# A change to a kernel

A Trainium2 kernel in Tile. Each change is traced through the code before it is run; then its result is given, and at the end why.

## The inputs

From the reference program:

~~~python
D_MODEL = 2048
BATCH = 1
SEQ = 256
DEPTH = 2
GRID_W = 64
POOL_WINDOWS = (2, 4, 8, 16)
POOL_GROUPS = 4
POOL_GROUP_W = D_MODEL // 16
POOL_W = POOL_GROUPS * POOL_GROUP_W
ATT_HEAD_DIM = 128
ATT_HEADS = (D_MODEL - POOL_W) // ATT_HEAD_DIM
ATT_KV_HEADS = 4
ATT_GROUP = ATT_HEADS // ATT_KV_HEADS
Q_W = ATT_HEADS * ATT_HEAD_DIM
KV_W = ATT_KV_HEADS * ATT_HEAD_DIM
Q_BLOCK = 128
ROPE_THETA = 10000.0
AB_IN_W = POOL_W + Q_W + 2 * KV_W
AB_OUT_W = POOL_W + Q_W
MLSTM_HEADS = 8
MLSTM_HEAD_DIM = D_MODEL // MLSTM_HEADS
MLSTM_W = MLSTM_HEADS * MLSTM_HEAD_DIM
MLSTM_CHUNK = 64
C_IN_W = 4 * MLSTM_W + 4 * MLSTM_HEADS
FORGET_BIAS = 3.0
D_FF = 5632
CONV_WIDTH = 3
NORM_EPS = 1e-6
kernel_name = "hybrid_pool_gqa_mlstm_convffn_encoder"
_drawn_inputs = setup_inputs
def setup_inputs(seed: int = 0) -> dict:
    key = jax.random.key(seed)
    ks = jax.random.split(key, 20)
    n_even = (DEPTH + 1) // 2
    n_odd = DEPTH // 2
    f32 = jnp.float32
    def dense(k, shape, fan_in):
        return jax.random.normal(k, shape, f32) * (fan_in ** -0.5)
    def gain(k, shape):
        return 1.0 + 0.02 * jax.random.normal(k, shape, f32)
    x = jax.random.normal(ks[0], (BATCH, SEQ, D_MODEL), f32)
    norm_mix = gain(ks[1], (DEPTH, D_MODEL))
    norm_ffn = gain(ks[2], (DEPTH, D_MODEL))
    w_in_ab = dense(ks[3], (n_even, D_MODEL, AB_IN_W), D_MODEL)
    pool_w = dense(ks[4], (n_even, POOL_GROUPS, POOL_GROUP_W, POOL_GROUP_W), POOL_GROUP_W)
    pool_scale = gain(ks[5], (n_even, POOL_W))
    q_norm = gain(ks[6], (n_even, ATT_HEAD_DIM))
    k_norm = gain(ks[7], (n_even, ATT_HEAD_DIM))
    w_out_ab = dense(ks[8], (n_even, AB_OUT_W, D_MODEL), AB_OUT_W)
    w_in_c = dense(ks[9], (n_odd, D_MODEL, C_IN_W), D_MODEL)
    gate_base = jnp.array([0.0, FORGET_BIAS, 0.0, FORGET_BIAS], f32)[None, :, None]
    b_gate_c = (gate_base + 0.1 * jax.random.normal(ks[10], (n_odd, 4, MLSTM_HEADS), f32)).reshape(
        n_odd, 4 * MLSTM_HEADS
    )
    h_norm_c = gain(ks[11], (n_odd, MLSTM_W))
    w_out_c = dense(ks[12], (n_odd, MLSTM_W, D_MODEL), MLSTM_W)
    w_up = dense(ks[13], (DEPTH, D_MODEL, 2 * D_FF), D_MODEL)
    conv_w = dense(ks[14], (DEPTH, CONV_WIDTH, 2 * D_FF), CONV_WIDTH)
    conv_b = 0.02 * jax.random.normal(ks[15], (DEPTH, 2 * D_FF), f32)
    w_down = dense(ks[16], (DEPTH, D_FF, D_MODEL), D_FF)
    return {
        "x": x,
        "norm_mix": norm_mix,
        "norm_ffn": norm_ffn,
        "w_in_ab": w_in_ab,
        "pool_w": pool_w,
        "pool_scale": pool_scale,
        "q_norm": q_norm,
        "k_norm": k_norm,
        "w_out_ab": w_out_ab,
        "w_in_c": w_in_c,
        "b_gate_c": b_gate_c,
        "h_norm_c": h_norm_c,
        "w_out_c": w_out_c,
        "w_up": w_up,
        "conv_w": conv_w,
        "conv_b": conv_b,
        "w_down": w_down,
    }
def setup_inputs(seed=0):
    import zlib
    import numpy as np
    out = dict(_drawn_inputs(seed))
    spreads = {}
    factors = {'pool_scale': 4.151,
     'q_norm': 8.0,
     'k_norm': 8.0,
     'h_norm_c': 23.05,
     'norm_ffn': 3.138,
     'conv_b': 3.208}
    for name, (base, spread) in spreads.items():
        noise = np.random.default_rng([zlib.crc32(name.encode()), seed]).standard_normal(out[name].shape)
        drawn = base * np.exp(spread * noise) if base else spread * noise
        out[name] = jnp.asarray(drawn.astype(out[name].dtype))
    for name, factor in factors.items():
        out[name] = (out[name] * factor).astype(out[name].dtype)
    return out
~~~

## The kernel

This version passes the check below. Parts that the changes do not touch are left out, as marked.

~~~python
from contextlib import ExitStack
import numpy as np
import concourse.bass as bass
import concourse.tile as tile
from concourse import mybir
from concourse._compat import with_exitstack
F32 = mybir.dt.float32
F32R = mybir.dt.float32r
AF = mybir.ActivationFunctionType
ALU = mybir.AluOpType
AX = mybir.AxisListType
PSUM = bass.MemoryType.PSUM
P = 128
D = 2048
S = 256
KT = D // P
# ... lines 17 to 19 left out
HD = 128
# ... lines 21 to 26 left out
DFF = 5632
FT = DFF // P
FCH = [4, 8, 8, 8, 8, 8]
CH = 8
NEG = -1.0e30
NGATE = 96 + 8
# ... lines 33 to 40 left out
C_PSC = C_CONV + 2 * 88 * 4
# ... lines 42 to 44 left out
A_COS = A_QN + 512
# ... lines 46 to 48 left out
M_MSK = 0
# ... lines 50 to 71 left out
class Stream:
# ... lines 73 to 85 left out
    def load(self, pieces=1):
# ... lines 87 to 94 left out
        if pair and got[0][0] == got[1][0] == "half" and got[0][1] is got[1][1] and got[0][2] == 0:
            sync.dma_start(self.raw.both(j), got[0][1].rearrange("p (a n) -> p a n", a=2))
        else:
            for k, e in enumerate(got):
                w, kind, src = self.raw.at(j + k), e[0], e[1]
                if kind == "half":
# ... lines 101 to 125 left out
        pin, sync, add = self.tc.keep_in_program_order, self.nc.sync, self.nc.gpsimd
# ... lines 127 to 161 left out
    def split(self, then=None):
# ... lines 163 to 171 left out
        if pair:
            w, hl = self.raw.both(self.w[i][0]), self.hls.both(j)
            self.nc.scalar.copy(hl[:, :, 0], w)
            self.nc.vector.tensor_sub(hl[:, :, 1], w, hl[:, :, 0].bitcast(F32))
        else:
            w, hl = self.raw.at(self.w[i][0]), self.hls.at(j)
            for c in range(0, width, n):
                (self.nc.vector.tensor_copy if i + c == 0 else self.nc.scalar.copy)(
# ... lines 180 to 211 left out
    def add(self, gen, delay=0.0):
# ... lines 213 to 242 left out
def trunk(ctx: ExitStack, tc: tile.TileContext, gx, xT, xn, call, catt, cml, weights, make, out):
# ... lines 244 to 253 left out
    sm1 = pool("small1", 1)
# ... lines 255 to 283 left out
    def rsqrt(ss, n, scale, name):
        t = smp.tile([P, n], F32, tag=f"rv{n}", name=f"rv_{name}")
        v.tensor_scalar(t, ss, scale, EPS, ALU.mult, ALU.add)
# ... lines 287 to 291 left out
        v.tensor_scalar(e, e, -0.5, 1.5, ALU.mult, ALU.add)
# ... lines 293 to 298 left out
    wps = psp.tile([P, 512], F32, tag="ps", name="wps")
    wact = smp.tile([P, 8], F32, tag="qss", name="wact")
    a.activation(wact, mhalf, AF.Copy)
    for i in range(WARM):
        pe.matmul(wps[:, :256], warm[:, :P], warm, start=True, stop=True, skip_group_check=True)
    class Norm:
        def __init__(self, n):
# ... lines 306 to 308 left out
            self.blocks, self.R, self.rcol = 0, None, None
# ... lines 310 to 315 left out
        def block(self, b):
            for k in (4 * b, 4 * b + 2):
                tr = psp.tile([P, 2, S], F32, tag="ps", name=f"xt{self.n}_{k}")
                for j in range(2):
                    for t in range(2):
                        c = (k + j) * P
                        pe.transpose(tr[:, j, t * P : t * P + P], x[:, t, c : c + P], ident)
                for j in range(2):
                    self.parts(k + j, tr[:, j])
# ... lines 325 to 330 left out
        def high(self, j, src, gn):
            a.activation(self.xx[:, j, 0, :], src, AF.Copy, scale=gn)
        def low(self, j, src, gn):
            v.scalar_tensor_tensor(
                self.xx[:, j, 1, :], src, gn,
                self.xx[:, j, 0, :].bitcast(F32), ALU.mult, ALU.subtract)
        def squares(self, b):
            for t in range(2):
                sq = sm1.tile([P, 512], F32, tag="sq", name=f"sq{self.n}_{b}{t}")
                a.activation(sq, x[:, t, b * 512 : b * 512 + 512], AF.Square, accum_out=self.ss[:, t, b : b + 1])
        def finish(self):
# ... lines 342 to 347 left out
            if n % 2 == 0:
                rr = dram.tile([2, P], F32, tag="rr", name=f"rr{n}")
                g.dma_start(rr.rearrange("t p -> p t"), self.rcol)
                R = sm1.tile([P, S], F32, tag="R", name=f"R{n}")
                g.dma_start(R.rearrange("p (t q) -> p t q", t=2), rr.unsqueeze(0).to_broadcast([P, 2, P]))
                self.R = R
                return
            dg = sm1.tile([P, 2 * P + 16], F32, tag="dg", name=f"dg{n}")[:, : 2 * P]
# ... lines 356 to 359 left out
            pr = psp.tile([P, 512], F32, tag="ps", name=f"npr{n}")
            mm(pr[:, 0:S], ones, dg.rearrange("p a b -> p (a b)"), True, True)
            R = sm1.tile([P, S], F32, tag="R", name=f"R{n}")
            v.tensor_copy(R, pr[:, 0:S])
            self.R = R
    def stat_group(act, kts, name):
        ps = mmp.tile([P, 2, 2, S], F32, tag="mm", name=name)
# ... lines 367 to 398 left out
        ps = mmp.tile([P, 2, 512 if width > 256 else width], F32, tag="mm", name=name)
# ... lines 400 to 417 left out
    def gather(tp, ps, name):
        tb = tp.tile([P, 2, S], F32, tag="tb", name=f"tb_{name}")
        a.copy(tb, ps[:, :, 1, :])
        v.tensor_add(tb, ps[:, :, 0, :], tb)
        return tb
    def bc(ap, n):
        return ap.unsqueeze(1).to_broadcast([ap.shape[0], n, ap.shape[1]])
    def residual(ps, b, eng=None):
# ... lines 426 to 428 left out
    def out_proj(cat, norm, name, parts, ready):
        pss = [mmp.tile([P, 2, 512], F32, tag="mm", name=f"op{name}_{i}") for i in range(2)]
# ... lines 431 to 434 left out
        for b in range(NB):
            if b >= 2:
                ps = mmp.tile([P, 2, 512], F32, tag="mm", name=f"op{name}_{b}")
# ... lines 438 to 441 left out
            norm.add(b)
    def attention_layer(norm, nxt):
        with ExitStack() as es:
            def lp(name, bufs):
                return es.enter_context(tc.tile_pool(name=name, bufs=bufs, reuse_waits="tile"))
            kp, tp, t1p = lp("att_c", 1), lp("att_t", 2), lp("att_1", 1)
# ... lines 448 to 451 left out
            def block(ps, ti, dst, name):
                rot = tp.tile([P, 2, 512], F32, tag="rot", name=f"rot_{name}")
                ss = smp.tile([P, 8], F32, tag="qss", name=f"qss_{name}")
                sq = sm1.tile([P, 512], F32, tag="sq", name=f"hsq_{name}")[:, :P]
                for t in range(2):
                    for h in range(4):
                        a.activation(sq, ps[:, t, h * P : h * P + P], AF.Square,
                                     accum_out=ss[:, 4 * t + h : 4 * t + h + 1])
                for t in range(2):
# ... lines 461 to 467 left out
                    v.tensor_mul(rot[:, t, :].rearrange("p (h d) -> p h d", h=4),
                                 ps[:, t, :].rearrange("p (h d) -> p h d", h=4), bc(tab[:, ti, t], 4))
                    v.tensor_add(rot[:, t, :], rot[:, t, :], t2)
                yield 9.5
                def scales():
                    s3 = ss.rearrange("p (t h) -> p t h", t=2)
                    rc = norm.rcol.unsqueeze(2).to_broadcast([P, 2, 4])
                    for _ in range(2):
# ... lines 476 to 481 left out
                if name == "k":
                    yield from wv.wait(lambda: norm.blocks == NB)
                    fin = norm.finish()
# ... lines 485 to 491 left out
                for h2 in range(2):
                    if name != "k":
                        yield from wv.take("qt")
                    tr = psp.tile([P, 2, S], F32, tag="ps", name=f"tr_{name}{h2}")
                    for h in range(2):
                        for t in range(2):
                            c = (2 * h2 + h) * P
                            pe.transpose(tr[:, h, t * P : t * P + P], rot[:, t, c : c + P], ident)
                    d = dst(h2)
                    a.copy(d[:, 0], tr)
                    v.tensor_sub(d[:, 1], tr, d[:, 0].bitcast(F32))
# ... lines 503 to 508 left out
            def head(h, qt, hh, kt, vt, rq):
                yield from wv.take("pr")
                kv = h // GROUP
                sc = psp.tile([P, 2, S], F32, tag="ps", name=f"sc{h}")
# ... lines 513 to 521 left out
                v.scalar_tensor_tensor(mx, mx, -1.0, sl, ALU.mult, ALU.mult)
                pr = tp.tile([P, 2, S], F32, tag="pr", name=f"pr{h}")
                sm = smp.tile([P, 2], F32, tag="sm", name=f"sm{h}")
                for t in range(2):
                    a.activation(pr[:, t, :], sc[:, t, :], AF.Exp, bias=mx[:, t : t + 1], scale=sl[:, t : t + 1],
                                 accum_out=sm[:, t : t + 1])
                v.reciprocal(sm, sm)
                for t in range(2):
                    a.activation(pr[:, t, :], pr[:, t, :], AF.Copy, scale=sm[:, t : t + 1])
# ... lines 531 to 535 left out
                tr = psp.tile([P, 2, S], F32, tag="ps", name=f"ptr{h}")
                for s_ in range(2):
                    for t in range(2):
                        pe.transpose(tr[:, s_, t * P : t * P + P], pr[:, t, s_ * P : s_ * P + P], ident)
                pt = tp.tile([P, 2, 2, S], F32R, tag="pt", name=f"pt{h}")
                a.copy(pt[:, 0], tr)
                v.tensor_sub(pt[:, 1], tr, pt[:, 0].bitcast(F32))
# ... lines 543 to 545 left out
                ov = psp.tile([P, 2, S], F32, tag="ps", name=f"ov{h}")
                for s_ in range(2):
                    v_h = vt[:, 0, s_, kv * P : kv * P + P]
                    v_l = vt[:, 1, s_, kv * P : kv * P + P]
                    mm(ov[:, 0, :], v_h, pt[:, 0, s_, :], s_ == 0, False)
                    mm(ov[:, 0, :], v_h, pt[:, 1, s_, :], False, False)
                    mm(ov[:, 0, :], v_l, pt[:, 0, s_, :], False, s_ == 1)
                c = cat(4 + h)
                a.copy(c[:, 0, :], ov[:, 0, :])
                v.tensor_sub(c[:, 1, :], ov[:, 0, :], c[:, 0, :].bitcast(F32))
                done.add(h)
            def xx(k):
                return norm.xx[:, k]
            def ahead(k):
                if k + 3 < KT:
                    norm.parts(k + 2, a_x[:, k + 2])
                    norm.parts(k + 3, a_x[:, k + 3])
            def x_in(b):
                nc.sync.dma_start(x[:, :, b * 512 : b * 512 + 512], xn[:, :, b * 512 : b * 512 + 512])
            def squares(k):
                if k < 4:
                    x_in(k // 2 + 2)
                if 2 <= k < 10:
                    norm.squares(k // 2 - 1)
                if k == 8:
                    norm.blocks = NB
                if k == 10:
                    nc.sync.dma_start(cst[:, C_CONV:], call[:, C_CONV:])
            def tables(k):
# ... lines 575 to 579 left out
                if k == 14:
                    for i in range(4):
                        gn = kc[:, A_QN + i * P : A_QN + (i + 1) * P]
                        tr = kc[:, A_COS + (i % 2) * 2 * P : A_COS + (i % 2 + 1) * 2 * P]
                        v.tensor_mul(tab[:, i], tr.rearrange("p (t d) -> p t d", t=2), bc(gn, 2))
# ... lines 585 to 589 left out
            def q_block(ps, qb, gap):
                yield from wv.wait(lambda: qb == 0 or f"q{qb - 1}" in done)
                qt = []
                def dst(i):
                    qt.append(tp.tile([P, 2, 2, S], F32R, tag="qt", name=f"qt{qb}{i}"))
# ... lines 595 to 602 left out
            def pool_group(ps, g2):
                if g2 == 0:
                    pw = tp.tile([P, 4, P], F32, tag="rot", name="pw")
                    a.dma_start(pw.rearrange("p g d -> p (g d)"), catt[:, A_PW : A_PW + 512])
                    inv = tp.tile([P, 4, S], F32, tag="rot", name="inv")
# ... lines 608 to 610 left out
                u = gather(tp, ps, f"pool{g2}")
                v.tensor_mul(u, u, bc(norm.R, 2))
                yield 0.6
                pad = tp.tile([P, 2, S + 16], F32, tag="q0", name=f"pad{g2}")
                for j in range(2):
# ... lines 616 to 623 left out
                    while n < w:
                        nx = t1p.tile([P, S + 16], F32, tag=(f"w{j}", f"qt2{j}")[n.bit_length() % 2],
                                      name=f"w{gi}_{n}")
# ... lines 627 to 634 left out
                py = psp.tile([P, 2, S], F32, tag="ps", name=f"py{g2}")
                for j in range(2):
                    mm(py[:, j, :], pw[:, 2 * g2 + j, :], pad[:, j, :S], True, True)
                for j in range(2):
                    c = cat(2 * g2 + j)
                    scale = cst[:, C_PSC + 2 * g2 + j : C_PSC + 2 * g2 + j + 1]
                    a.activation(c[:, 0, :], py[:, j, :], AF.Copy, scale=scale)
                    v.scalar_tensor_tensor(c[:, 1, :], py[:, j, :], scale, c[:, 0, :].bitcast(F32),
                                           ALU.mult, ALU.subtract)
                done.add(f"pool{g2}")
            kc = tp.tile([P, A_PW], F32, tag="rot", name="katt")
            g.tensor_copy(gcol, gx0[:, :NG])
            srcs = [(j, gx0[:, NG + j * S : NG + j * S + S], gx0[:, j : j + 1]) for j in range(2)]
            norm.high(*srcs[0])
            def then(j):
                norm.low(*srcs[j])
                if j == 0:
                    norm.high(*srcs[1])
# ... lines 653 to 664 left out
            vf = tp.tile([P, 2, 512], F32, tag="rot", name="vf")
            for t in range(2):
                a.activation(vf[:, t, :], ps[:, t, :], AF.Copy, scale=norm.rcol[:, t : t + 1])
            a.copy(vt[:, 0], vf)
# ... lines 669 to 682 left out
    def mlstm_layer(norm, nxt):
        with ExitStack() as es:
            def lp(name, bufs):
                return es.enter_context(tc.tile_pool(name=name, bufs=bufs, reuse_waits="tile"))
            kp, tp, t1p = lp("ml_c", 1), lp("ml_t", 2), lp("ml_1", 1)
# ... lines 688 to 692 left out
            def xx(k):
                return norm.at(k)
# ... lines 695 to 697 left out
            def gates(ps):
                gn = t1p.tile([P, 2, P], F32, tag="arg", name="gn")
                g.memset(gn, 0.0)
                for t in range(2):
                    a.activation(gn[:, t].rearrange("p (c h) -> p c h", c=4)[:, :, :MH],
                                 ps[:, t, MD : MD + 32].rearrange("p (c h) -> p c h", c=4),
                                 AF.Copy, scale=norm.rcol[:, t : t + 1])
                yield 3.0
                tr = psp.tile([P, S], F32, tag="ps", name="gtr")[:NGATE]
                for t in range(2):
                    pe.transpose(tr[:, t * P : t * P + P], gn[:, t, :NGATE], ident)
                pre = kp.tile([NGATE, S], F32, tag="pre", name="pre")
                v.tensor_scalar_add(pre, tr, kc[:NGATE, M_BG : M_BG + 1])
                ra = t1p.tile([40, 4, S], F32, tag="og", name="rows_a")
                rb = t1p.tile([40, 4, S], F32, tag="at", name="rows_b")
                la, le, ll, B, gg, M, E, on = (r[:, j, :] for r in (ra, rb) for j in range(4))
                f = gg
                a.copy(f, pre[64:104, :])
                a.activation(la, f, AF.Abs)
                a.activation(le, la, AF.Exp, scale=-1.0)
                a.activation(le, le, AF.Ln, bias=1.0)
# ... lines 719 to 722 left out
                v.tensor_tensor_scan(B[0:8], on[0:8], ll[0:8], 0.0, ALU.mult, ALU.add)
                v.tensor_tensor_scan(B[32:40, ::-1], on[32:40], ll[32:40, ::-1], 0.0, ALU.mult, ALU.add)
# ... lines 725 to 728 left out
                a.activation(E, E, AF.Exp, scale=-1.0)
# ... lines 730 to 733 left out
                cols = psp.tile([P, 2, 2, 40], F32, tag="ps", name="cols")
# ... lines 735 to 745 left out
            def scaled(ps, name, scale):
                u = gather(tp, ps, name)
                v.scalar_tensor_tensor(u, u, scale, bc(norm.R, 2), ALU.mult, ALU.mult)
                r = tp.tile([P, 2, 2, S], F32R, tag=name[0] + "hl", name=f"hl_{name}")
                a.copy(r[:, 0], u)
# ... lines 751 to 756 left out
            up = kc[:, M_MSK + 2 * P : M_MSK + 3 * P]
            masks = [low, upz, zlow, up]
            def head(h, q, kk, vt, hh):
# ... lines 760 to 771 left out
                qk = psp.tile([P, 2, S], F32, tag="ps", name=f"qk{h}")
# ... lines 773 to 779 left out
                for i, (t, d, c, n, o) in enumerate(blocks):
                    v.scalar_tensor_tensor(arg[:, o : o + n], qk[:, t, c : c + n], 1.0, arg[:, o : o + n],
                                           ALU.mult, ALU.mult, accum_out=den[:, i : i + 1])
                r = smp.tile([P, 4], F32, tag="denr", name=f"denr{h}")
                v.scalar_tensor_tensor(r, den, -1.0, den, ALU.mult, ALU.max)
# ... lines 785 to 788 left out
                v.scalar_tensor_tensor(A[:, 0, 0:P], arg[:, 0:P], r[:, 0:1], A[:, 0, 0:P], ALU.mult, ALU.add)
                v.tensor_scalar_mul(A[:, 1, :], arg[:, 3 * P : 5 * P], r[:, 2:3])
                v.scalar_tensor_tensor(A[:, 1, P:S], arg[:, 5 * P : 6 * P], r[:, 3:4], A[:, 1, P:S],
                                       ALU.mult, ALU.add)
                yield 5.0
                tr = psp.tile([P, 2, S], F32, tag="ps", name=f"atr{h}")
                for s_ in range(2):
                    for t in range(2):
                        pe.transpose(tr[:, s_, t * P : t * P + P], A[:, t, s_ * P : s_ * P + P], ident)
                at = t1p.tile([P, 2, 2, S], F32R, tag="at", name=f"at{h}")
                a.copy(at[:, 0], tr)
                v.tensor_sub(at[:, 1], tr, at[:, 0].bitcast(F32))
                yield 3.2
                av = psp.tile([P, 2, MD], F32, tag="ps", name=f"av{h}")
                for t in range(2):
                    for s_ in range(2):
                        a_h, a_l = (at[:, i, s_, t * P : t * P + P] for i in range(2))
                        vh, vl = (vt[:, i, s_, hh * MD : hh * MD + MD] for i in range(2))
                        mm(av[:, t, :], a_h, vh, t == 0 and s_ == 0, False)
                        mm(av[:, t, :], a_h, vl, False, False)
                        mm(av[:, t, :], a_l, vh, False, t == 1 and s_ == 1)
                ss = smp.tile([P, 2], F32, tag="hss", name=f"hss{h}")
                hn = tp.tile([P, 2, MD], F32, tag="hn", name=f"hn{h}")
                for t in range(2):
                    a.activation(hn[:, t, :], av[:, t, :], AF.Square, accum_out=ss[:, t : t + 1])
                r = rsqrt(ss, 2, 1.0 / MD, f"h{h}")
                for t in range(2):
                    a.activation(hn[:, t, :], av[:, t, :], AF.Copy, scale=r[:, t : t + 1])
                hns[h] = hn
            def gated(ps, heads):
                og = t1p.tile([P, 2, len(heads) * MD], F32, tag="og", name=f"og{heads[0]}")
                for t in range(2):
                    a.activation(og[:, t, :], ps[:, t, :], AF.Exp, scale=nrcol[:, t : t + 1])
                yield 1.2
                for i, h in enumerate(heads):
                    o = og[:, :, i * MD : i * MD + MD]
                    v.tensor_scalar_add(o, o, 1.0)
                    for t in range(2):
                        tc.keep_in_program_order(v.reciprocal(o[:, t], o[:, t]))
                        yield 2.5
                    yield from wv.wait(lambda: h in hns)
                    hn = hns[h]
                    tc.keep_in_program_order(v.tensor_mul(hn, hn, o))
                    yield 4.5
                    tr = psp.tile([P, 2, S], F32, tag="ps", name=f"htr{h}")
                    for e in range(2):
                        for t in range(2):
                            pe.transpose(tr[:, e, t * P : t * P + P], hn[:, t, e * P : e * P + P], ident)
                    for e in range(2):
                        c = cat(2 * h + e)
                        gn = cst[:, C_HN + 2 * h + e : C_HN + 2 * h + e + 1]
                        a.activation(c[:, 0, :], tr[:, e, :], AF.Copy, scale=gn)
                        v.scalar_tensor_tensor(c[:, 1, :], tr[:, e, :], gn, c[:, 0, :].bitcast(F32),
                                               ALU.mult, ALU.subtract)
                    done.add(h)
            hns, done = {}, set()
            wv.add(norm.finish(), 6.0)
            for hp in range(MH // 2):
                vf = t1p.tile([P, 2, 512], F32, tag="vf", name=f"mvf{hp}")
                for c, n in ((0, MD + 32), (MD, MD)) if hp == 0 else ((0, 512),):
                    ps = mov_group(xx, f"mv{hp}_{c}", n)
                    if hp + c == 0:
                        wv.until(lambda: norm.rcol is not None)
                        wv.add(gates(ps))
                    n = min(n, 512 if hp else MD)
                    for t in range(2):
                        a.activation(vf[:, t, c : c + n], ps[:, t, :n], AF.Copy, scale=norm.rcol[:, t : t + 1])
                vt = t1p.tile([P, 2, 2, 512], F32R, tag="vt", name=f"mvt{hp}")
                a.copy(vt[:, 0], vf)
                v.tensor_sub(vt[:, 1], vf, vt[:, 0].bitcast(F32))
                if hp == 0:
                    nrcol = kp.tile([P, 2], F32, tag="nrcol", name="nrcol")
                    v.tensor_scalar_mul(nrcol, norm.rcol, -1.0)
                for hh in range(2):
                    h = 2 * hp + hh
                    q = scaled(stat_group(xx, list(range(KT)), f"mq{h}"), f"q{h}", MD ** -0.5)
                    kk = scaled(stat_group(xx, list(range(KT)), f"mk{h}"), f"k{h}", 1.0)
                    wv.add(head(h, q, kk, vt, hh))
                wv.add(gated(mov_group(xx, f"mo{hp}"), [2 * hp, 2 * hp + 1]))
            def ready(i):
                wv.until(lambda: set(range(6 + 2 * i)) <= done)
            out_proj(cat, nxt, "1", ML_PARTS, ready)
    def ffn_layer(layer, norm, nxt):
# ... lines 872 to 898 stand in the diff
                    stat_part(ps, xx, list(range(4 * q, 4 * q + 4)), q == 0, q == KT // 4 - 1)
# ... lines 900 to 908 stand in the diff
                    ks = slice(8 * h, 8 * h + 8)
                    tc.keep_in_program_order(
                        v.tensor_add(vv[:, 0], norm.xx[:, ks, 0, :].bitcast(F32), norm.xx[:, ks, 1, :].bitcast(F32)))
                    yield 5.0
                    q = vv[:, 0].rearrange("p (a k) (t c) -> p a k t c", k=2, t=2)
                    a11, a21, a12, a22 = (q[:, :, k, t, :] for k in range(2) for t in range(2))
                    raw = vv[:, 1].rearrange("p k s -> p (k s)").rearrange("p (j a c) -> p j a c", j=4, a=4)
                    s1, s2, s3, s4 = (raw[:, j] for j in range(4))
                    v.tensor_sub(s1, a21, a22)
                    v.tensor_add(s3, a11, a21)
                    yield 3.0
                    v.scalar_tensor_tensor(s2, s1, -1.0, a11, ALU.mult, ALU.subtract)
                    v.tensor_sub(s4, s3, a12)
                    v.tensor_sub(s4, s4, a22)
                    yield 4.0
                    for j in range(4):
                        hi, lo = (sx[:, j, 4 * h : 4 * h + 4, i, :] for i in range(2))
                        a.copy(hi, raw[:, j])
                        v.tensor_sub(lo, raw[:, j], hi.bitcast(F32))
                        yield 2.0
            def product(bank, act, w, c, first, last):
                (xh, xl), (wh, wl) = act, (w[:, j, c : c + 512] for j in range(2))
                mm(bank, xh, wh, first, False)
                mm(bank, xh, wl, False, False)
                mm(bank, xl, wh, False, last)
                wv.tick(0.68)
            def block_of(k, t):
                return [norm.xx[:, k, j, t * P : t * P + P] for j in range(2)]
            def sum_of(j, p):
                return [sx[:, j, p, i, :] for i in range(2)]
            def quads(fs, c, i0, name):
                def bank(j):
                    return psp.tile([P, 512], F32, tag="ps", name=f"p{j}_{name}")
                def part(j):
                    return cp1.tile([P, 512], F32, tag=f"c{j}", name=f"c{j}_{name}")
                m = KT // 2
                r0, r1 = norm.rcol[:, 0:1], norm.rcol[:, 1:2]
                for p in range(m):
                    ends = p == 0, p == m - 1
                    if p == 0:
                        wv.until(lambda: not late)
                        late.update((0, 2))
                    hl = st.next()
                    if p == 0:
                        b1, b5 = bank(1), bank(5)
                    product(b1, block_of(2 * p, 0), hl, 0, *ends)
                    product(b5, sum_of(0, p), hl, 512, *ends)
                    hl = st.next()
                    if p == 0:
                        b6, b4 = bank(6), bank(4)
                    product(b6, sum_of(1, p), hl, 0, *ends)
                    product(b4, block_of(2 * p + 1, 1), hl, 512, *ends)
                    if p == m - 1:
                        c12, c21, c22 = part(12), part(21), part(22)
                        a.activation(c12, b1, AF.Copy, scale=n0)
                        a.activation(c21, b1, AF.Copy, scale=r1)
                        a.activation(c22, b5, AF.Copy, scale=r1)
                        v.scalar_tensor_tensor(c12, b6, n0, c12, ALU.mult, ALU.add)
                    yield
                for p in range(m):
                    hl = st.next()
                    product(b5, sum_of(3, p), hl, 512, False, p == m - 1)
                    product(b6, sum_of(2, p), hl, 0, False, p == m - 1)
                    if p == m - 1:
                        v.scalar_tensor_tensor(c21, b6, r1, c21, ALU.mult, ALU.add)
                        v.tensor_add(c22, c22, c21)
                        v.scalar_tensor_tensor(c21, b4, r1, c21, ALU.mult, ALU.subtract)
                        v.scalar_tensor_tensor(c12, b5, n0, c12, ALU.mult, ALU.add)
                    if p % 4 in (1, 2):
                        yield
                    if p % 2:
                        hl = st.next()
                        for n in range(2):
                            product(b1, block_of(2 * (p - 1 + n) + 1, 0), hl, n * 512, False, p - 1 + n == m - 1)
                        if p == m - 1:
                            c11 = part(11)
                            a.activation(c11, b1, AF.Copy, scale=r0)
                            gt = g_of(c)
                            wv.add(finish(c12, c22, fs[2:], gt, i0 + 2, name), 3.0)
                            wv.add(finish(c11, c21, fs[:2], gt, i0, name), 11.0)
# ... lines 989 to 1004 stand in the diff
                pss = [psp.tile([P, 512], F32, tag="ps", name=f"end{i}") for i in range(2)]
                n = len(kts)
                def terms(i, k, hl):
                    t, c0, c1 = parts[i]
                    ps = pss[i][:, : c1 - c0]
                    wh, wl = (hl[:, j, k % 2 * 512 + c0 : k % 2 * 512 + c1] for j in range(2))
                    xh, xl = (gt[:, k, j, t * P : t * P + P] for j in range(2))
                    mm(ps, xh, wh, k == kts[0], False)
                    mm(ps, xh, wl, False, False)
                    mm(ps, xl, wh, False, k == kts[-1])
                for k in kts[:-2]:
                    if k % 2 == 0:
                        hl = st.next()
                    for i in range(2):
                        terms(i, k, hl)
                hl = st.next()
                for i, (t, c0, c1) in enumerate(parts):
                    for k in kts[-2:]:
                        terms(i, k, hl)
                    xs = x[:, t, b * 512 + c0 : b * 512 + c1]
                    v.tensor_add(xs, xs, pss[i][:, : c1 - c0])
                    nc.sync.dma_start(out[:, t, b * 512 + c0 : b * 512 + c1], xs)
            def down(c, gt, b):
                kts = list(range(FCH[c]))
                last = c == len(FCH) - 1
                if last and nxt is None and b == NB - 1:
                    down_end(gt, b, kts)
                    return
                ps = mmp.tile([P, 2, 512], F32, tag="mm", name=f"dn{layer}_{c}_{b}")
                for k in range(0, len(kts), 4):
                    mov_part(ps, lambda k: gt[:, k], kts[k : k + 4], k == 0, k == len(kts) - 4)
                    if k < len(kts) - 4:
                        yield
                residual(ps, b)
                if last and nxt is None:
                    nc.sync.dma_start(out[:, :, b * 512 : b * 512 + 512], x[:, :, b * 512 : b * 512 + 512])
                elif last:
                    nxt.add(b)
                yield
            wv.add(norm.finish(), 4.0)
            sx = xsp.tile([P, 4, KT // 2, 2, P], F32R, tag="sx", name=f"sx{layer}")
            n0 = xsp.tile([P, 64], F32, tag="n0", name=f"n0_{layer}")[:, 0:1]
            def sums_ready():
                yield from wv.wait(lambda: norm.R is not None)
                v.tensor_scalar_mul(n0, norm.rcol[:, 0:1], -1.0)
                yield from sums()
            wv.add(sums_ready(), 14.0)
            st.raw.parts[1:] = [lp(f"fw{layer}", 1).tile([P, 2, CH * P], F32, tag="w", name=f"fw{layer}")]
            st.hls.parts[1:] = [lp(f"fh{layer}", 1).tile([P, 2, 2, CH * P], F32R, tag="hl", name=f"fh{layer}")]
            n = (st.n_load - st.at) % 2
            st.la, st.sa, st.wide = 9, 4, (st.n_load + n, st.at + 2 * len(_ffn_plan(layer)))
            gts, run, late = {}, {}, set()
            def g_of(c):
                if c not in gts:
                    gts[c] = actp.tile([P, 8, 2, S], F32R, tag=f"B{c % 2}", name=f"g{layer}_{c}")
                return gts[c]
            for step in _ffn_plan(layer):
                kind, c = step[:2]
                key = step[:3]
                if key not in run:
                    f0 = sum(FCH[:c])
                    run[key] = (up(f0 + step[2], g_of(c), step[2]) if kind == "n" else
                                down(c, gts[c], step[2]) if kind == "d" else
                                quads([f0 + 4 * step[2] + j for j in range(4)], c, 4 * step[2], f"{layer}_{c}{step[2]}"))
                next(run[key], None)
            for e in run.values():
                assert next(e, None) is None
            st.la, st.sa, st.wide = 5, 2, None
    norms = [Norm(0), None]
    norms[1] = Norm(1)
    attention_layer(norms[0], norms[1])
    norms.append(Norm(2))
    ffn_layer(0, norms[1], norms[2])
    norms.append(Norm(3))
    mlstm_layer(norms[2], norms[3])
    ffn_layer(1, norms[3], None)
def _stat(w, kts):
    k = len(kts)
    t = w.reshape(k, P, 2, P)[:, :, :, :]
    return t.reshape(k // 4, 4, P, 2, P).transpose(0, 2, 1, 3, 4).reshape(k // 4, P, CH * P)
# ... lines 1085 to 1110 left out
def _up_chunks(w):
    t = w.reshape(KT // 4, 4, P, 2, FT, P)
    return np.ascontiguousarray(t.transpose(4, 0, 2, 1, 3, 5)).reshape(FT * (KT // 4), P, CH * P)
# ... lines 1114 to 1124 left out
def _ffn_plan(layer):
    slots = []
    for c, n in enumerate(FCH):
        fill = [("n", c, i) for i in range(n) if not any(u[0] == c and u[1] == i // 4 for u in UNITS[layer])]
        if c:
            per = len(fill) // NB
            fill = sum(([*fill[per * b : per * b + per], ("d", c - 1, b)] for b in range(NB)), [])
            if c == 2 and any(u[:2] == (1, 1) for u in UNITS[layer]):
# ... lines 1133 to 1135 left out
    here = [[] for _ in slots]
    one, two = KT // 2, KT * 3 // 8
    for c, h, lo, hi, kind in UNITS[layer]:
        long = 1.25 if kind == 3 else 1.0
        step = (hi - lo - 1.5) / (one * long + two)
        for k in range(one + two):
# ... lines 1142 to 1151 left out
def _quad_chunks(w, units):
    four, last = [], []
    for c, h, *_ in units:
        f = sum(FCH[:c]) + 4 * h
        t = w.reshape(KT // 2, 2, P, 2, FT, P)[:, :, :, :, f : f + 4]
# ... lines 1157 to 1161 left out
def _ffn_order(layer, up, dn, four, last):
# ... lines 1163 to 1165 left out
    for step in _ffn_plan(layer):
# ... lines 1167 to 1169 left out
        for n in (n, n + 1):
            if kind == "n":
                seq.append(up[(sum(FCH[:c]) + i) * 4 + n])
# ... lines 1173 to 1176 left out
            u = [e[:2] for e in UNITS[layer]].index((c, i))
            made = UNITS[layer][u][4]
# ... lines 1179 to 1182 left out
            q, key = four[u, at], f"{layer}{c}{i}_{at}"
            if n >= 2 * m:
                seq.append(("made", ((key, 1, 2), q[:, 1024:1536])) if made == 1 else ("left", q[:, 512:1536]))
            elif n % 2:
                seq.append(("made", ((key, 2, 4),)) if made in (1, 2) else ("chain", q[:, 1024:2048]))
            else:
                seq.append((("made", "have")[made == 3], (q[:, 0:512], (key, 0, 1))) if made else ("sum", q[:, 0:1024]))
    return seq
def _pairs(layer, four):
    return [(f"{layer}{c}{h}_{p}", made, four[u, p]) for u, (c, h, _, _, made) in enumerate(UNITS[layer]) if made
            for p in range(KT // 2)]
def _make_steps(make, pairs, places):
    for (key, kind, q), (at, gap) in zip(pairs, places):
        for part in range(4):
            make.setdefault(at + part * gap, []).append((key, kind, part, q))
def _constants():
    rows = S // GRID_W
    row = np.repeat(np.arange(rows), GRID_W).astype(np.float32)
    col = np.tile(np.arange(GRID_W), rows).astype(np.float32)
    half = HD // 2
    inv = (1.0 / (np.float32(THETA) ** (np.arange(0, half, 2, dtype=np.float32) / np.float32(half)))).astype(np.float32)
    ar, ac = row[:, None] * inv[None, :], col[:, None] * inv[None, :]
    ang = np.concatenate([ar, ar, ac, ac], axis=-1).astype(np.float32)
    cos, sin = np.cos(ang), np.sin(ang)
    sign = np.tile(np.repeat(np.array([-1.0, 1.0], np.float32), 32), 2)
    sin = sin * sign[None, :]
    cs = np.stack([cos.reshape(2, P, HD), sin.reshape(2, P, HD)])
    cs = cs.transpose(2, 0, 1, 3).reshape(P, 512).astype(np.float32)
    t = np.arange(S)
    cnt = np.stack([np.clip(t + w // 2, 0, S) - np.clip(t - w // 2, 0, S) for w in WINDOWS])
    invc = np.broadcast_to((np.float32(1.0) / cnt.astype(np.float32)).reshape(1, -1), (P, 4 * S))
    i = np.arange(P)
    low = np.where(i[None, :] <= i[:, None], 0.0, NEG).astype(np.float32)
    up = np.where(i[None, :] >= i[:, None], 0.0, NEG).astype(np.float32)
    z = np.zeros((P, P), np.float32)
    masks = np.concatenate([z, low, up, z], axis=1)
    return cs, invc, masks
def kernel(**inputs):
    import concourse.bacc as _bacc
    from concourse.bass_utils import run_bass_kernel_spmd as _run
    f32 = np.float32
    i = {k: np.ascontiguousarray(val) for k, val in inputs.items()}
    cs, invc, masks = _constants()
    def per_part(vec):
        return vec.reshape(-1, P).T
    gains = np.concatenate(
        [per_part(i[n][l]) for l in range(2) for n in ("norm_mix", "norm_ffn")], axis=1)
    conv = []
    for l in range(2):
        parts = [per_part(i["conv_w"][l, j]) for j in range(3)] + [per_part(i["conv_b"][l])]
        conv.append(np.stack(parts, axis=2).reshape(P, 88 * 4))
    call = np.concatenate(
        [np.eye(P, dtype=f32), np.ones((P, P), f32)] + conv
        + [per_part(i["pool_scale"][0]), per_part(i["h_norm_c"][0])], axis=1)
    assert call.shape[1] == NC_ALL
    def rolled(vec):
        return vec.reshape(2, 2, 32)[:, ::-1].reshape(HD)
    def rep(vec):
        return np.broadcast_to(vec.reshape(1, -1), (P, vec.size))
    qn, kn = i["q_norm"][0], i["k_norm"][0]
    catt = np.concatenate(
        [rep(qn), rep(rolled(qn)), rep(kn), rep(rolled(kn)), cs,
         i["pool_w"][0].transpose(1, 0, 2).reshape(P, 512), invc], axis=1)
    assert catt.shape[1] == NC_ATT
    bgate = np.zeros((2, 2, 32), f32)
    bgate[:, :, :MH] = i["b_gate_c"][0].reshape(2, 2, MH).transpose(1, 0, 2)
    cml = np.concatenate([masks, bgate.reshape(P, 1)], axis=1)
    wgate = i["w_in_c"][0][:, 4 * D :].reshape(KT, P, 2, 2, MH).transpose(1, 0, 3, 2, 4).reshape(P, KT, 32)
    wv0 = i["w_in_c"][0][:, 2 * D : 2 * D + MD].reshape(KT, P, MD).transpose(1, 0, 2)
    m_g = np.concatenate([wv0, wgate], axis=2).reshape(P, KT * (MD + 32))
    a_in, a_out = _att_chunks(i["w_in_ab"][0], i["w_out_ab"][0])
    m_in, m_out = _ml_chunks(i["w_in_c"][0], i["w_out_c"][0])
    xT = i["x"][0].T.reshape(KT, P, S).transpose(1, 0, 2)
    arrays = {
        "gx": np.concatenate([gains, xT[:, 0:2].reshape(P, 2 * S)], axis=1), "xT": xT[:, 2:],
        "xn": i["x"][0].reshape(2, P, D).transpose(1, 0, 2),
        "call": call, "catt": catt, "cml": cml, "m_g": m_g,
        "a_in": a_in, "a_out": a_out, "m_in": m_in, "m_out": m_out,
    }
    for l in range(2):
        arrays[f"up{l}"] = _two(_up_chunks(i["w_up"][l]))
# ... lines 1264 to 1270 stand in the diff
        return [("plain", t[name][j]) for j in range(arrays[name].shape[0])]
    def halves(name):
        return [("half", e, h) for e in (t[name][j] for j in range(arrays[name].shape[0])) for h in range(2)]
    def ffn(l):
        return _ffn_order(l, halves(f"up{l}"), halves(f"dn{l}"), t[f"q{l}"], t[f"b{l}"])
    n = 3 * (MD + 32)
    vg = [("plain", t["m_g"][:, c : min(c + n, m_g.shape[1])]) for c in range(0, m_g.shape[1], n)]
    pairs = [_pairs(l, t[f"q{l}"]) for l in range(2)]
    att, ml = chunks("a_in") + chunks("a_out"), vg + chunks("m_in") + chunks("m_out")
    weights = att + ffn(0)
    places = [[(24 + 13 * k // 2, 3) for k in range(8)] + [(76 + 9 * k, 4) for k in range(8)]
              + [(150 + 4 * k, 2) for k in range(8)] + [(180 + 10 * k, 5) for k in range(8)]
              + [(264 + 8 * k, 4) for k in range(8)]]
    at = len(weights) + len(ml)
    places.append([(at - 240 + 11 * k, 5) for k in range(7)] + [(at - 162 + 38 * k // 5, 4) for k in range(21)]
                  + [(at + 17 * k, 8) for k in range(12)])
    make = {}
    for l in range(2):
        _make_steps(make, pairs[l], places[l])
    weights = weights + ml + ffn(1)
    with tile.TileContext(nc, schedule_with_timeline_sim=True) as tc:
        trunk(tc, t["gx"], t["xT"], t["xn"], t["call"], t["catt"], t["cml"], weights, make, o)
    r = _run(nc, [{f"in_{k}": val for k, val in arrays.items()}], core_ids=[0])
    y = r.results[0]["out"]
    return np.ascontiguousarray(y.transpose(1, 0, 2)).reshape(1, S, D)
~~~

## The check

Each version is built for the chip and then run in the instruction-level simulator with its race detector on. The run must end, and the outputs must be finite and agree with the reference within bounds. A version can fail by a data race, a semaphore race, a deadlock, NaN or inf, wrong values, a read of memory that it has not written, or a refusal by the build. The simulator fills memory that was never written with NaN and refuses most reads of bytes that still belong to an earlier tile. Tile gives a tile its slot at its first write; tiles of one tag take their slots in the order in which the code first writes them, while other ready work may be reordered; a deadlock over slots is found when the kernel is built. The race detector takes semaphore waits and drains, with what follows from them, as order. Queue order serves between TensorE's matmuls and transposes, except in the row-tile case below; on another engine it does not order a compute instruction's write after an earlier compute instruction's read, whatever the distance. It also counts as data races, when nothing orders them, two engines on one PSUM bank and 32-partition quadrant, reads included; two matmuls from different row tiles of one tiling mode into one bank and quadrant; and two Pool instructions in which different Q7 cores both read or both write the same 16 partitions, the cores being counted from each operand's start partition. A wait on an engine's compute instruction covers its earlier compute instructions. Most reads of SBUF or PSUM bytes last written under another tensor's name are refused, padding included.

## Change 1, to the kernel above

~~~diff
--- before.py
+++ after.py
@@ -872,27 +872,31 @@
         with ExitStack() as es:
             def lp(name, bufs):
                 return es.enter_context(tc.tile_pool(name=name, bufs=bufs, reuse_waits="tile"))
-            tp = lp(f"ff{layer}", 2)
-            xsp = cp1 = lp(f"fs{layer}", 1)
+            tp = xsp = cp1 = lp(f"fs{layer}", 1)
+            half = [None]
             def cw(tl, j):
                 c = C_CONV + layer * 88 * 4 + tl * 4 + j
                 return cst[:, c : c + 1]
             def xx(k):
                 return norm.at(k)
             def tail(u, f, gt, i):
-                y = tp.tile([P, 2, S], F32, tag="y", name=f"y{layer}_{f}")
-                for j in range(2):
-                    tl = f + j * FT
-                    a.activation(y[:, j, :], u[:, j, :], AF.Identity, scale=cw(tl, 1), bias=cw(tl, 3))
-                    v.scalar_tensor_tensor(y[:, j, 1:S], u[:, j, 0 : S - 1], cw(tl, 0), y[:, j, 1:S],
-                                           ALU.mult, ALU.add)
-                    v.scalar_tensor_tensor(y[:, j, 0 : S - 1], u[:, j, 1:S], cw(tl, 2), y[:, j, 0 : S - 1],
-                                           ALU.mult, ALU.add)
-                s_ = y[:, 0, :]
+                y, t0 = (tp.tile([P, 2, 2, S], F32, tag=tag, name=f"{tag}{layer}_{f}") for tag in ("y", "t0"))
+                for n in range(2):
+                    for j in range(2):
+                        tl = f + n + j * FT
+                        a.activation(y[:, n, j], u[:, n, j], AF.Identity, scale=cw(tl, 1), bias=cw(tl, 3))
+                        a.activation(t0[:, n, j], u[:, n, j], AF.Copy, scale=cw(tl, 0))
+                        a.activation(u[:, n, j], u[:, n, j], AF.Copy, scale=cw(tl, 2))
+                y4, a4, b4 = (e.rearrange("p n j s -> p (n j) s") for e in (y, t0, u))
+                v.tensor_add(y4[:, :, 1:S], y4[:, :, 1:S], a4[:, :, 0 : S - 1])
+                v.tensor_add(y4[:, :, 0 : S - 1], y4[:, :, 0 : S - 1], b4[:, :, 1:S])
+                s_, g = y[:, :, 0], gt[:, i : i + 2]
                 a.activation(s_, s_, AF.Silu)
-                v.tensor_mul(s_, s_, y[:, 1, :])
-                a.copy(gt[:, i, 0, :], s_)
-                v.tensor_sub(gt[:, i, 1, :], s_, gt[:, i, 0, :].bitcast(F32))
+                v.tensor_mul(s_, s_, y[:, :, 1])
+                a.copy(g[:, :, 0], s_)
+                v.tensor_sub(g[:, :, 1], s_, g[:, :, 0].bitcast(F32))
+            def two(f):
+                return tp.tile([P, 2, 2, S], F32, tag="tb", name=f"tb_{layer}_{f}")
             def up(f, gt, i):
                 ps = mmp.tile([P, 2, 2, S], F32, tag="mm", name=f"up{layer}_{f}")
                 for q in range(KT // 4):
@@ -900,9 +904,15 @@
                     if q == 1:
                         yield
                 wv.until(lambda: norm.R is not None)
-                u = gather(tp, ps, f"up{layer}_{f}")
-                v.tensor_mul(u, u, bc(norm.R, 2))
-                tail(u, f, gt, i)
+                if i % 2 == 0:
+                    half[0] = two(f)
+                u = half[0]
+                a.copy(u[:, i % 2], ps[:, :, 1, :])
+                v.tensor_add(u[:, i % 2], ps[:, :, 0, :], u[:, i % 2])
+                if i % 2:
+                    u4 = u.rearrange("p n j s -> p (n j) s")
+                    v.tensor_mul(u4, u4, bc(norm.R, 4))
+                    tail(u, f - 1, gt, i - 1)
             def sums():
                 vv = actp.tile([P, 2, KT // 2, S], F32, tag="B1", name=f"v{layer}")
                 for h in range(2):
@@ -989,16 +999,17 @@
                         if p % 4 == 3:
                             yield
             def finish(top, bottom, fs, gt, i0, name):
+                u = two(fs[0])
                 for n, f in enumerate(fs):
                     tr = psp.tile([P, 2, S], F32, tag="ps", name=f"tr{layer}_{f}")
                     for j in range(2):
                         for t, src in enumerate((top, bottom)):
                             c = (2 * j + n) * P
                             pe.transpose(tr[:, j, t * P : t * P + P], src[:, c : c + P], ident)
-                    u = tp.tile([P, 2, S], F32, tag="tb", name=f"tb_{layer}_{f}")
-                    a.copy(u, tr)
-                    tail(u, f, gt, i0 + n)
-                    yield 4.0
+                    a.copy(u[:, n], tr)
+                    yield 1.0
+                tail(u, fs[0], gt, i0)
+                yield 3.0
                 late.discard(i0 % 4)
             def down_end(gt, b, kts):
                 parts = [(0, 0, 512), (1, 0, 512)]
@@ -1264,7 +1275,7 @@
         arrays[f"dn{l}"] = _two(_down_chunks(i["w_down"][l]))
         arrays[f"q{l}"], arrays[f"b{l}"] = _quad_chunks(i["w_up"][l], UNITS[l])
     arrays = {k: np.ascontiguousarray(val) for k, val in arrays.items()}
-    nc = _bacc.Bacc("TRN2", target_bir_lowering=False, num_devices=1, dynamic_dma_scratch_size=4096)
+    nc = _bacc.Bacc("TRN2", target_bir_lowering=False, num_devices=1, dynamic_dma_scratch_size=2048)
     t = {k: nc.dram_tensor(f"in_{k}", val.shape, F32, kind="ExternalInput").ap() for k, val in arrays.items()}
     o = nc.dram_tensor("out", (P, 2, D), F32, kind="ExternalOutput").ap()
     def chunks(name):
~~~

### Trace

1. The diff, hunk by hunk.
- Pools: `tp`, `xsp` and `cp1` become one pool `fs{layer}` with one buffer. `tp` had two buffers. `half = [None]` is new.
- `tail`: now handles two column tiles. `y` and the new `t0` are [P,2,2,S] F32, with tags "y" and "t0". It scales `u` in place, and a local `g` names `gt[:, i:i+2]`.
- `two`: a [P,2,2,S] tile of tag "tb".
- `up`: an even `i` takes `half[0]` and fills half 0. An odd `i` fills half 1, multiplies by R and calls `tail`.
- `finish`: one `two(fs[0])` is filled from two PSUM tiles "ps", with a yield between them; one `tail` follows.
- Builder: the DMA scratch size goes from 4096 to 2048.

2. Shapes in `tail`. `y4`, `a4` and `b4` are [P,4,256], since n and j are adjacent and contiguous. The adds cover 255 columns in each of four rows. `y[:, :, 0]` is [P,2,256] and `g[:, :, 0]` is the same, taken from `gt` of [P,8,2,S]. The largest pair is `i = 6`, slice 6:8. All sizes agree.

3. Does the new arithmetic keep the convolution? `y` takes weight 1 and the bias, `t0` takes weight 0 of `u`, and `u` is then overwritten by weight 2 of `u`. The overwrite comes last in code, after both reads, and Tile tracks that write-after-read. `y4[1:S] += a4[0:S-1]` is the left neighbour and `y4[0:S-1] += b4[1:S]` is the right one. These are the same three terms as before.

4. Is the name `g` a trap? Inside `tail` it is assigned, hence local, and the first use follows `s_, g = ...`. No other line in `tail` uses it as the Pool engine.

5. Is every byte written before it is read? `up` with i=0 writes `u[:, 0]` and i=1 writes `u[:, 1]`; the R multiply over four rows comes only after both. `finish` writes n=0 and n=1 before `tail`. `fs` has length 2, from `fs[2:]` and `fs[:2]` of four. `_ffn_plan` drops members of `fill` in whole groups of four (`i // 4`), so an even `i` is always followed by its odd partner. Pairing holds.

6. Engine legality. ACT reads PSUM and SBUF and writes SBUF. The vector add in `up` has one PSUM input, `ps[:, :, 0, :]`, and one SBUF input. Each `tr` is one bank: 2*256*4 = 2048 bytes. The operands are legal.

7. Space. Before, "y" and "tb" at 2048 bytes in two buffers made 8192 bytes. Now three tiles of 4096 bytes make 12288, a growth of 4096 bytes. The scratch constant falls by 2048. The pool totals stand in lines left out, so no total can be formed. Whether 2048 bytes of scratch suffice for the Pool-queue DMAs of `norm.finish` is also not decided by printed lines: the Trainium skill's page on debugging hangs names too many descriptors for the carveout as a cause of hangs, but gives no count for this size.

8. Slots: "tb", "y" and "t0" have one slot each. `up` now holds "tb" from its even step to its odd step. Can a `finish` come between? The plan for a chunk with one unit has `fill` of four and, with four output blocks, `per = 1`: n, d, n, d, n, d, n, d (chunk 2 apart, where the `if c == 2` branch gives another order). In the other chunks a `down` step stands between an even and an odd `up`, and quad steps are inserted as well. `finish` is added with `wv.add(..., 3.0)` and `wv.add(..., 11.0)` and runs from the ticks of the matmuls. Nothing in `up` waits for `late` or for a running `finish`; only `quads` at p == 0 has `wv.until(lambda: not late)`.

9. Such an interleaving, traced:
- `up` i=0: `a.copy(u[:, 0], ...)` is the first write of tile U, which takes the "tb" slot.
- `finish`: `a.copy(u[:, 0], tr)` is the first write of tile F of tag "tb", second in order. It must wait for U's release.
- `finish`: after its 1.0 yield, `tail` writes `y` (call it YF) and `t0` (TF), which in code order are the next tiles of tags "y" and "t0".
- `up` i=1: fills `U[:, 1]`, multiplies, then `tail` writes YU and TU.

10. Can the scheduler reorder out of this? U's second half is ready work and may go ahead of F's copy. U's release, however, needs its last readers, `a.activation(y[:, n, j], u[:, n, j], ...)` and the rest of `tail`. The first of these is YU's first write, and YU comes after YF in tag "y". YF's first write reads F. F waits for U. The chain is U -> YU -> YF -> F -> U, which is a cycle. With two buffers per tag there would be room for both; here there is one.

11. Does the opposite interleaving close too? If F is first written before U's even half, F's `tail` comes before U's, and the orders in "tb" and "y" agree. If F starts between the halves but its `tail` falls after the odd `up`, they agree as well. Only a `finish` whose whole fill and `tail` lie between the halves is fatal. It spans about 1.0 of the weaver's units.

12. How likely is that placement? Each quad unit yields two finishes. `places` lists 40 made pairs per layer; at eight per unit that is five units, so at least ten finishes per layer. The even-to-odd window holds one `up`, often a `down`, and quad steps, which is about half of the running time while c has a unit. `UNITS` and the weaver's body are left out, so exact positions are not readable. No printed line forbids the window.

13. Remaining places. Two finishes of one unit start 8 units apart; the first needs about 1.0 to its tail, so their orders should agree. `late.discard(i0 % 4)` still follows the tail. PSUM "ps" tiles held by a waiting `finish` would only tighten the cycle.

14. Weighing. Values, shapes and first writes hold. Space and scratch stay open. The single-slot "tb", held across two `up` steps while a woven `finish` takes "tb", "y" and "t0" in the opposite order, forms a cycle in any schedule in which a `finish` falls inside a pair. With many finishes this is likely somewhere. The forecast is a deadlock over slots, found when the kernel is built.

Verdict before the run: it deadlocks (chance of passing: 27 in 100).

### Result

The version deadlocked.

~~~text
DeadlockException: Deadlock detected!
Tile tb_0_34_6258 (needed by I-6264, InstTensorCopy from kernel.py::1009) is waiting for a slot of tag 'tb' of pool 'fs0' (bufs=1); all of that tag's slots are held by tb_0_30_6065.
Tile p1_0_51_6500 (needed by I-6502, InstMatmult from kernel.py::283) is waiting for a slot of tag 'ps' of pool 'ps' (bufs=4); all of that tag's slots are held by tr0_32_6374, tr0_33_6386, tr0_34_6259, tr0_35_6273.
If the tiles on a line above must be live at the same time, raise bufs= for their tag or give some of them another tag.
  line 1302, in kernel: with tile.TileContext(nc, schedule_with_timeline_sim=True) as tc:
~~~

## Trying a fix

Steps 9 to 11 found it: `tb_0_30` is the open pair of `up`, and `tb_0_34` of `finish` (line 1009) waits; the four `tr0_*` tiles then starve `p1_0_51`. Every "tb" fill must run unbroken into its `tail`, in `finish` too; the even half can stay in PSUM.

~~~diff
--- before.py
+++ after.py
@@ -906,9 +906,10 @@
                 wv.until(lambda: norm.R is not None)
                 if i % 2 == 0:
-                    half[0] = two(f)
-                u = half[0]
-                a.copy(u[:, i % 2], ps[:, :, 1, :])
-                v.tensor_add(u[:, i % 2], ps[:, :, 0, :], u[:, i % 2])
-                if i % 2:
+                    half[0] = ps
+                else:
+                    u = two(f - 1)
+                    for n, e in enumerate((half[0], ps)):
+                        a.copy(u[:, n], e[:, :, 1, :])
+                        v.tensor_add(u[:, n], e[:, :, 0, :], u[:, n])
                     u4 = u.rearrange("p n j s -> p (n j) s")
                     v.tensor_mul(u4, u4, bc(norm.R, 4))
@@ -1008,7 +1009,6 @@
                             pe.transpose(tr[:, j, t * P : t * P + P], src[:, c : c + P], ident)
                     a.copy(u[:, n], tr)
-                    yield 1.0
                 tail(u, fs[0], gt, i0)
-                yield 3.0
+                yield 5.0
                 late.discard(i0 % 4)
             def down_end(gt, b, kts):
~~~

Each "tb" tile is now filled and consumed without a yield, so "tb", "y" and "t0" are taken in one order. SBUF grows by nothing. The new risk is "mm": likely two slots, one held by the even half while a `down` uses the other. That works if the left-out plan never opens an `up` inside an unfinished `down`. The smaller DMA scratch remains untested in a run; a pass is likely. Chance of passing: 77 in 100.

The patched version passed the check.

The pass confirms that the crossing is gone, and that the scratch and SBUF total pass; neither hunk was run alone, and nothing ran on a chip. The patch cures the fault and keeps the paired `tail`. It gives up early release of the even "mm" tile and the `yield 1.0` points. "Every "tb" fill must run unbroken" is too strong: another slot or separate tags could also serve. Two "mm" slots and the plan's order were guesses at left-out lines.

## Why change 1 failed

The first half of the rule is in the check: tiles of one tag are first written in code order; and a slot passes on only after its tile's last use. A one-slot tile is therefore at risk when those uses need, by data, by tag order or by a fixed engine order, a later first write of its tag, or of a tag that another generator has taken. Before the change `tp` had two buffers, and `u` was filled and consumed within one step. Whether "y" and "t0" or TensorE order closed the cycle stays open.

On a chip. The build stops while the instructions are being ordered, so no program exists and nothing reaches a chip.

The trace in hindsight. Steps 8 to 10 decided it: the single "tb" slot held between the two halves while a `finish` takes the tag. False: step 9, "after its 1.0 yield": `yield 1.0` runs for each of two `n`, so `tail` follows 2.0. Steps 11 ("It spans about 1.0") and 13 ("about 1.0 to its tail") repeat it. Step 11, "Only a `finish` whose whole fill and `tail` lie between the halves is fatal": a `finish` filled before the even half, with its `tail` after the odd, crosses too (not run), so that step's "F's `tail` comes before U's" is not assured either. Step 13 sets the "ps" tiles aside as tightening; they are the message's second line. Step 12 rested on the unprinted `UNITS`. The doubts over scratch and space are settled for this check: the patched version keeps 2048 and the same SBUF tiles.

To carry over. When a tile that can hold the last free slot of its tag lives across a yield, check whether another interleaved generator takes the same tag before the code that releases the first tile, and whether that release must wait for the other generator's work.
